# A change to a kernel

A Trainium2 kernel in Tile. Each change is traced through the code before it is run; then its result is given, and at the end why.

## The inputs

From the reference program:

~~~python
D_MODEL = 1024
BATCH = 1
SEQ = 512
DEPTH = 1
N_POOL_GROUPS = 4
POOL_GROUP_DIM = 128
POOL_WIDTH = N_POOL_GROUPS * POOL_GROUP_DIM
POOL_WINDOWS = (2, 4, 8, 16)
ATT_HEADS = 4
ATT_QK_DIM = 64
ATT_V_DIM = 2 * ATT_QK_DIM
ATT_QK_WIDTH = ATT_HEADS * 2 * ATT_QK_DIM
ATT_WIDTH = ATT_HEADS * ATT_V_DIM
Q_BLOCK = 128
REC_HEADS = 4
REC_K_DIM = 128
REC_V_DIM = 128
REC_K_WIDTH = REC_HEADS * REC_K_DIM
REC_WIDTH = REC_HEADS * REC_V_DIM
REC_CHUNK = 64
N_BRANCHES = 3
FFN_HIDDEN = ((math.ceil(8 * D_MODEL / 3) + 255) // 256) * 256
NORM_EPS = 1e-6
IN_SIZES = (
    POOL_WIDTH,
    ATT_QK_WIDTH, ATT_QK_WIDTH, ATT_WIDTH,
    REC_K_WIDTH, REC_K_WIDTH, REC_K_WIDTH,
    REC_WIDTH, REC_WIDTH,
    N_BRANCHES * D_MODEL,
)
IN_COLS = (POOL_WIDTH + 2 * ATT_QK_WIDTH + ATT_WIDTH + 3 * REC_K_WIDTH
           + 2 * REC_WIDTH + N_BRANCHES * D_MODEL)
kernel_name = "hybrid_pool_diffattn_hgrn2_encoder"
_drawn_inputs = setup_inputs
def setup_inputs(seed: int = 0) -> dict:
    key = jax.random.key(seed)
    ks = jax.random.split(key, 21)
    f32 = jnp.float32
    nrm = lambda k, shape: jax.random.normal(k, shape, f32)
    return {
        "x": nrm(ks[0], (BATCH, SEQ, D_MODEL)),
        "norm1_g": 1.0 + 0.02 * nrm(ks[1], (DEPTH, D_MODEL)),
        "w_in": nrm(ks[2], (DEPTH, D_MODEL, IN_COLS)) * D_MODEL ** -0.5,
        "pool_w": nrm(ks[3], (DEPTH, N_POOL_GROUPS, POOL_GROUP_DIM, POOL_GROUP_DIM)) * POOL_GROUP_DIM ** -0.5,
        "pool_scale": 1.0 + 0.1 * nrm(ks[4], (DEPTH, POOL_WIDTH)),
        "lam_q1": 0.1 * nrm(ks[5], (DEPTH, ATT_QK_DIM)),
        "lam_k1": 0.1 * nrm(ks[6], (DEPTH, ATT_QK_DIM)),
        "lam_q2": 0.1 * nrm(ks[7], (DEPTH, ATT_QK_DIM)),
        "lam_k2": 0.1 * nrm(ks[8], (DEPTH, ATT_QK_DIM)),
        "diff_norm_g": 1.0 + 0.02 * nrm(ks[9], (DEPTH, ATT_V_DIM)),
        "hgrn_lb": 0.5 * nrm(ks[10], (2, DEPTH, REC_K_WIDTH)),
        "hgrn_norm_g": 1.0 + 0.02 * nrm(ks[11], (DEPTH, REC_V_DIM)),
        "w_up_pool": nrm(ks[12], (DEPTH, POOL_WIDTH, D_MODEL)) * POOL_WIDTH ** -0.5,
        "w_up_attn": nrm(ks[13], (DEPTH, ATT_WIDTH, D_MODEL)) * ATT_WIDTH ** -0.5,
        "w_up_rec": nrm(ks[14], (DEPTH, REC_WIDTH, D_MODEL)) * REC_WIDTH ** -0.5,
        "w_out": nrm(ks[15], (DEPTH, D_MODEL, D_MODEL)) * D_MODEL ** -0.5,
        "norm2_g": 1.0 + 0.02 * nrm(ks[16], (DEPTH, D_MODEL)),
        "w_ffn_in": nrm(ks[17], (DEPTH, D_MODEL, 2 * FFN_HIDDEN)) * D_MODEL ** -0.5,
        "w_ffn_out": nrm(ks[18], (DEPTH, FFN_HIDDEN, D_MODEL)) * FFN_HIDDEN ** -0.5,
        "final_norm_g": 1.0 + 0.02 * nrm(ks[19], (D_MODEL,)),
    }
def setup_inputs(seed=0):
    import zlib
    import numpy as np
    out = dict(_drawn_inputs(seed))
    spreads = {}
    factors = {'lam_q1': 64.0,
     'lam_k2': 3.634,
     'diff_norm_g': 6.507,
     'hgrn_norm_g': 22.987,
     'norm2_g': 4.542,
     'final_norm_g': 8.061,
     'pool_scale': 3.42}
    for name, (base, spread) in spreads.items():
        noise = np.random.default_rng([zlib.crc32(name.encode()), seed]).standard_normal(out[name].shape)
        drawn = base * np.exp(spread * noise) if base else spread * noise
        out[name] = __import__('jax').numpy.asarray(drawn.astype(out[name].dtype))
    for name, factor in factors.items():
        out[name] = (out[name] * factor).astype(out[name].dtype)
    return out
~~~

## The kernel

This version passes the check below. Parts that the changes do not touch are left out, as marked.

~~~python
from contextlib import ExitStack, contextmanager
from itertools import islice
import numpy as np
import concourse.bass as bass
import concourse.tile as tile
from concourse import mybir
from concourse.masks import make_identity
from concourse._compat import with_exitstack
F32 = mybir.dt.float32
F32R = mybir.dt.float32r
U8 = mybir.dt.uint8
AF = mybir.ActivationFunctionType
ALU = mybir.AluOpType
PSUM = bass.MemoryType.PSUM
P = 128
S = 512
D = 1024
NB = S // P
KT = D // P
HEADS = 4
FFN = 2816
FT = FFN // P
EPS = 1e-6
WINDOWS = (2, 4, 8, 16)
LEVELS = (1, 2, 4, 8, 16, 32, 64)
OFF = {n: 512 * i for i, n in enumerate(("u", "aq", "ak", "av", "rq", "rf", "rb", "ri", "rg"))}
# ... lines 27 to 29 left out
class Pipe:
    def __init__(self):
        self.t = 0.0
        self.events = {}
    def mark(self, name):
        self.events[name] = self.t
    def run(self, streams):
        live = [[g, 0.0, None] for g in streams]
        while live:
# ... lines 39 to 42 left out
            free = [s for s in live if s[2] is None]
            assert free, [s[2] for s in live]
            s = next((s for s in free if s[1] <= self.t), None)
            if s is None:
# ... lines 47 to 50 left out
            except StopIteration:
                live = [o for o in live if o is not s]
                continue
            s[1] = self.t
            if y is not None and y[0] == "w":
                s[1] = self.t + y[1]
            elif y is not None:
                s[2] = y
@with_exitstack
def encoder_kernel(ctx: ExitStack, tc: tile.TileContext, x, norm1_g, w_in, pool_w, pool_scale,
                   lam_q1, lam_k1, lam_q2, lam_k2, diff_norm_g, hgrn_lb, hgrn_norm_g,
                   w_up_pool, w_up_attn, w_up_rec, w_out, norm2_g, w_ffn_in, w_ffn_out,
# ... lines 63 to 66 left out
    def pool(name, bufs=1, **kw):
        return tc.tile_pool(name=name, bufs=bufs, **kw)
    def mm(out_, lhsT, rhs, start, stop, chain=False):
        i = nc.tensor.matmul(out_, lhsT=lhsT, rhs=rhs, start=start, stop=stop, skip_group_check=chain)
        tc.keep_in_program_order(i)
        n = 1
        for d in rhs.shape[1:]:
            n *= d
        pipe.t += max(0.107, n * 0.0004167 + 0.002) if rhs.dtype == F32R else max(0.216, n * 0.001667 + 0.004)
# ... lines 76 to 78 left out
    def pad(where, nbytes, name):
        where.tile([P, nbytes // 4], F32, name=name, bufs=1)
    pad(ctx.enter_context(pool("top", side="right")), 192, "top")
    const = ctx.enter_context(pool("const"))
    wraw = ctx.enter_context(pool("wraw", 2))
    wsp = ctx.enter_context(pool("wsp", 3))
    small = ctx.enter_context(pool("small", 6))
    psum = ctx.enter_context(pool("psum", 3, space=PSUM))
    def bank(name, shape=(P, 512)):
        return psum.tile(list(shape), F32, name=name, bufs=2 if name == "tp" else 3)
    x2d = x[0]
# ... lines 90 to 96 stand in the diff
    nc.vector.memset(onesD, 1.0 / P)
    mhalf = const.tile([P, 8], F32, name="mhalf")
    nc.vector.memset(mhalf, -0.5)
    masks = const.tile([P, len(LEVELS), P], U8, name="masks")
    vecs = const.tile([14, P], F32, name="vecs")
    vcol = const.tile([P, 14], F32, name="vcol")
# ... lines 103 to 107 left out
    gain_r = vcol[:, 13:14]
    def pow_mhalf(dst, src):
        return nc.gpsimd.tensor_tensor(out=dst, in0=src, in1=mhalf[:, :src.shape[1]], op=ALU.pow).ins
    def rsqrt_eps(dst, mean):
        ms = small.tile([P, 8], F32, name="ms")[:, :mean.shape[1]]
        eng = nc.vector if mean.space == PSUM else nc.gpsimd
# ... lines 114 to 125 stand in the diff
            self.chunk, self.view, self.a, self.b, self.wpool = chunk, view, a, b, wpool
            chunk.left += 1
        def ready(self):
            return True
        def split(self):
            self.hi, self.lo = split_w(self.view(self.chunk.raw), self.a, self.b, self.wpool)
            self.chunk.left -= 1
    def split_w(view, a, b, wpool=None):
        hi = (wpool or wsp).tile([P, a, b], F32R, name="whi")
        lo = (wpool or wsp).tile([P, a, b], F32R, name="wlo")
        nc.scalar.copy(out=hi, in_=view)
        nc.vector.tensor_tensor(out=lo, in0=view, in1=hi.bitcast(F32), op=ALU.subtract)
        return hi, lo
    class Jobs:
        def __init__(self):
            self.jobs, self.chunks, self.parts = [], [], []
            self.i = self.c = self.p = 0
            self.held = 0
            self.loaded = None
        limit = 3
        def add(self, parts, body):
            self.jobs.append((parts, body))
            for p in parts:
                if p not in self.parts:
                    self.parts.append(p)
                if p.chunk not in self.chunks:
# ... lines 152 to 158 stand in the diff
                    self.c += 1
                    continue
                if self.p < len(self.parts):
                    p = self.parts[self.p]
                    if p.ready() and p.chunk.raw is not None and (p in need or p.wpool or self.held < self.limit):
                        p.split()
# ... lines 165 to 168 left out
        def stream(self, n):
            for parts, body in islice(self.jobs, self.i, self.i + n):
                self.i += 1
                self.pump(parts)
                yield from body(*parts)
                later = [p for ps, _ in self.jobs[self.i:self.i + 1] for p in ps]
                self.held -= sum(1 for p in parts if p not in later and not p.wpool)
                self.pump()
    jobs = Jobs()
    class PairChunk:
        def __init__(self, src1, src2):
            self.srcs, self.raw, self.left = (src1, src2), None, 0
            self.where = None
        def ready(self):
            return self.where is None or self.where in LAST
        def load(self):
            self.raw = (LAST[self.where] if self.where else wraw).tile([P, 2, KT, P], F32, name="raw")
            self.sums = None
            for c, src in enumerate(self.srcs):
                last = nc.sync.dma_start(out=self.raw[:, c], in_=src).ins
            return last
        def add(self):
            half = KT // 2 * P
            sums = self.sums = LAST["ws"].tile([P, 4, half], F32, name="sums", bufs=1)
            w11, w12 = strided(self.raw, 0, [[1, half]]), strided(self.raw, half, [[1, half]])
            nc.vector.tensor_tensor(out=strided(sums, 0, [[2 * half, 2], [1, half]]),
                                    in0=strided(self.raw, 0, [[3 * half, 2], [1, half]]),
                                    in1=strided(self.raw, 2 * half, [[0, 2], [1, half]]), op=ALU.add)
            nc.vector.tensor_tensor(out=sums[:, 3], in0=sums[:, 2], in1=w11, op=ALU.add)
            nc.vector.tensor_tensor(out=sums[:, 1], in0=sums[:, 3], in1=w12, op=ALU.add)
    @contextmanager
    def behind(after):
        with ExitStack() as st:
            for i in after:
                st.enter_context(tc.issue_after(i))
            yield
    class PairPart:
        wpool = None
        def __init__(self, chunk, which):
# ... lines 208 to 216 stand in the diff
            if self.which in (1, 2):
                if self.chunk.sums is None:
                    self.chunk.add()
                view = self.chunk.sums[:, 2:4] if self.which == 1 else self.chunk.sums[:, 0:2]
                hi = LAST["ws"].tile([P, 2, k * P], F32R, name="shi")
                nc.scalar.copy(out=hi, in_=view)
                lo = LAST["ws"].tile([P, 2, k * P], F32R, name="slo")
                nc.vector.tensor_tensor(out=lo, in0=view, in1=hi.bitcast(F32), op=ALU.subtract)
            elif self.which == 0:
                hi, lo = split_w(self.chunk.raw[:, 0], KT, P)
                hi, lo = (t.rearrange("p k c -> p (k c)").rearrange("p (n x) -> p n x", n=2) for t in (hi, lo))
            else:
                hi, lo = split_w(self.chunk.raw[:, 1, k:], k, P)
# ... lines 230 to 238 stand in the diff
        for i, (w, m) in enumerate(terms):
            for k in range(KT // 2):
                mm(ps, w[:, n, k, :], m[:, k, :], start and i == 0 and k == 0,
                   i == 2 and k == KT // 2 - 1, True)
                if k % 2:
                    yield
    class Forms:
        def __init__(self, hT):
            h, t = KT // 2, S // 2
            blocks = {n: tuple(x[:, a * h:a * h + h, b * t:b * t + t] for x in hT)
                      for n, a, b in (("r11", 0, 0), ("r12", 0, 1), ("r21", 1, 0), ("r22", 1, 1))}
            self.__dict__.update(blocks)
        def make(self, pool_, full, v):
            h, t = KT // 2, S // 2
            pad(pool_, 192, "forms_a")
            hi = pool_.tile([P, 4, h, t], F32R, name="fhi")
            lo = pool_.tile([P, 4, h, t], F32R, name="flo")
            f = {n: full[:, a * h:a * h + h, b * t:b * t + t]
                 for n, a, b in (("r11", 0, 0), ("r12", 0, 1), ("r21", 1, 0), ("r22", 1, 1))}
            v = [v[:, 2 * i:2 * i + 2].rearrange("p a (b t) -> p (a b) t", t=t) for i in range(4)]
            order = ("d", "n2", "n1", "n4")
            last = [None]
            def dve(form, **kw):
                with tc.issue_after(last[0]) if last[0] else ExitStack():
                    last[0] = form(**kw).ins
            def done(i):
                on_act = nc.scalar.copy(out=hi[:, i], in_=v[i]).ins
                setattr(self, order[i], (hi[:, i], lo[:, i]))
# ... lines 267 to 280 stand in the diff
        per = 1024 // nk
        for c in range(c0, c0 + ncols, step):
            n = min(step, c0 + ncols - c)
            ch = Chunk(v[:, :, c:c + n], nk, n)
            for j in range(0, n, per):
                yield Part(ch, lambda raw, j=j: raw[:, :, j:j + per], nk, per)
    def row_parts(w, kt0, nk, c0, wpool=None):
        v = w.rearrange("(kt p) c -> p kt c", p=P)
        for k in range(kt0, kt0 + nk, 4):
            n = min(4, kt0 + nk - k)
# ... lines 291 to 300 stand in the diff
        ws = slice(sub * P, sub * P + P)
        terms = [(part.hi, r[0]), (part.hi, r[1]), (part.lo, r[0])]
        if r_lo_last:
            terms[1:] = terms[:0:-1]
        for i, (w, m) in enumerate(terms):
            for k in range(nk):
                mm(ps[:, c], w[:, k, ws], m[:, k, c], i == 0 and k == 0, i == 2 and k == nk - 1)
                if k % 2:
                    yield
    def rows_mm(ps, a, bs, parts, per, ks=range(KT)):
        terms = [(a[0], "hi"), (a[1], "hi"), (a[0], "lo")]
        for i, (l, j) in enumerate(terms):
            for k in ks:
                mm(ps, l[:, k, bs], getattr(parts[k // per], j)[:, k % per, :],
                   i == 0 and k == 0, i == 2 and k == KT - 1)
                if k % 2:
                    yield
    def norm_rows(src, g_b, work, after=None):
        sq = work.tile([P, D], F32, name="hrow")
        ss = small.tile([P, 1], F32, name="ss")
        with tc.issue_after(after) if after is not None else ExitStack():
            nc.scalar.activation(out=sq, in_=src, func=AF.Square, scale=D ** -0.5, accum_out=ss)
        rstd = small.tile([P, 1], F32, name="rstd")
        on_pool = rsqrt_eps(rstd, ss)
        h = work.tile([P, D], F32, name="hrow")
        for half in range(2):
            cs = slice(half * 512, half * 512 + 512)
# ... lines 328 to 333 stand in the diff
        for j in range(4):
            c = half * 4 + j
            transpose(pt[:, j, :], h[:, c * P:(c + 1) * P], ident)
# ... lines 337 to 348 stand in the diff
    stY = ExitStack()
    yr = stY.enter_context(pool("yr", side="right"))
    hT = (hTp.tile([P, KT, S], F32R, name="hT_hi"), hTp.tile([P, KT, S], F32R, name="hT_lo"))
    w_in2 = w_in[0]
    w_cols = w_in2.rearrange("(kt p) c -> p kt c", p=P)
    st0 = ExitStack()
    xp = st0.enter_context(pool("xp", 4))
    xw = st0.enter_context(pool("xw", 3))
# ... lines 357 to 363 stand in the diff
        nc.sync.dma_start(out=t, in_=xblk[b])
        xt.append(t)
        if b >= 1:
            c = OFF[("rq", "rf", "rb")[b - 1]]
            t = xraw.tile([P, KT, P], F32, name="raw0")
            nc.sync.dma_start(out=t, in_=w_cols[:, :, c:c + P])
# ... lines 370 to 375 left out
    for i, l in enumerate((lam_q1, lam_k1, lam_q2, lam_k2)):
        nc.sync.dma_start(out=lam4[:, i, :], in_=l.broadcast_to([P, 64]))
    maskf = xg.tile([P, len(LEVELS), P], F32, name="maskf")
    nc.sync.dma_start(out=maskf, in_=c_masks)
    class First:
        wpool = None
    first = []
    def first_split(after):
        f = First()
        with tc.issue_after(after):
            f.hi, f.lo = split_w(first_raw[len(first)], KT, P)
        first.append(f)
    h01 = [norm_rows(xt[b], g_b, xw) for b in range(2)]
    on_act = []
    for b in range(2):
        where = ("tp", "rc")[b]
        rows_T(h01[b][0], hT, b, 0, h01[1][1], where)
        on_act.append(rows_T(h01[b][0], hT, b, 1, h01[1][1], where))
        if b == 0:
            first_split(on_act[0])
    h23 = [norm_rows(xt[b], g_b, xw, on_act[1])[0] for b in range(2, 4)]
    first_split(on_act[1])
    first_split(on_act[1])
    jobs.held = 3
    def small_vectors():
        vt = bank("tp")
        transpose(vt[:, 0:14], vecs, ident[0:14, 0:14])
        nc.vector.tensor_copy(out=vcol, in_=vt[:, 0:14])
        nc.vector.tensor_scalar(out=gain_a, in0=vcol[:, 12:13], scalar1=1.0 - (0.8 - 0.6), scalar2=None, op0=ALU.mult)
        raw_lb = vcol[:, 4:12]
        sm = xg.tile([P, 8], F32, name="sm")
        rs = xg.tile([P, 8], F32, name="rs")
        nc.vector.tensor_tensor(out=sm, in0=raw_lb, in1=raw_lb, op=ALU.subtract)
        nc.scalar.activation(out=sm, in_=sm, func=AF.Exp)
        nc.vector.reciprocal(out=rs, in_=sm)
        nc.vector.tensor_tensor(out=sm, in0=sm, in1=rs, op=ALU.mult)
        nc.vector.tensor_tensor(out=lb, in0=sm, in1=sm, op=ALU.subtract)
        nc.vector.tensor_scalar(out=om, in0=lb, scalar1=-1.0, scalar2=1.0, op0=ALU.mult, op1=ALU.add)
        lsum = xg.tile([P, 2], F32, name="lsum")
        ltmp = xg.tile([P, 64], F32, name="ltmp")
        for i in range(2):
            nc.vector.tensor_tensor_reduce(out=ltmp, in0=lam4[:, 2 * i, :], in1=lam4[:, 2 * i + 1, :], scale=1.0,
                                           scalar=0.0, op0=ALU.mult, op1=ALU.add, accum_out=lsum[:, i:i + 1])
        nc.scalar.activation(out=lsum, in_=lsum, func=AF.Exp)
        nc.vector.tensor_tensor(out=nlam, in0=lsum[:, 1:2], in1=lsum[:, 0:1], op=ALU.subtract)
        nc.vector.tensor_scalar(out=nlam, in0=nlam, scalar1=0.8 - 0.6, scalar2=None, op0=ALU.subtract)
# ... lines 422 to 433 stand in the diff
        sq = tmp.tile([P, S], F32, name="sqo", bufs=bufs)
        nc.scalar.activation(out=sq, in_=o_ps, func=AF.Square)
        nc.scalar.activation(out=og, in_=o_ps, func=AF.Copy, scale=gain)
        yield ("w", 1.3)
        sp = bank("tp")
        for b in range(NB):
            mm(sp[:, b:b + 1], sq[:, b * P:(b + 1) * P], onesD, True, True)
        r = small.tile([P, NB], F32, name="rso")
        if r0 is None:
            rsqrt_eps(r, sp[:, 0:NB])
        else:
            m = small.tile([P, NB], F32, name="mo")
            nc.vector.tensor_tensor(out=m, in0=sp[:, 0:NB], in1=r0, op=ALU.mult)
            nc.vector.tensor_tensor(out=m, in0=m, in1=r0, op=ALU.mult)
            nc.vector.tensor_scalar(out=m, in0=m, scalar1=EPS, scalar2=None, op0=ALU.add)
            pow_mhalf(r, m)
            nc.vector.tensor_tensor(out=r, in0=r, in1=r0, op=ALU.mult)
        yield ("w", 3.55)
        rb = bank("tp")
        for b in range(NB):
# ... lines 454 to 459 left out
    def gate_job(idx, dt):
        def body(part):
            ps = bank("mm")
            yield from cols_mm(ps, part, hT, KT)
# ... lines 464 to 467 left out
    def up_job(idx, dt, y, first, last_hl):
        def body(part):
            ps = bank("mm")
            yield from cols_mm(ps, part, y(), 4, dt % 2)
            sg = gate_sb.pop((idx, dt))
            if first:
                nc.vector.tensor_tensor(out=merged[:, dt, :], in0=ps, in1=sg, op=ALU.mult)
                return
            nc.vector.tensor_tensor(out=sg, in0=ps, in1=sg, op=ALU.mult)
            nc.vector.tensor_tensor(out=merged[:, dt, :], in0=merged[:, dt, :], in1=sg, op=ALU.add)
            if last_hl:
                hi, lo = last_hl()
                nc.scalar.copy(out=hi[:, dt, :], in_=merged[:, dt, :])
                nc.vector.tensor_tensor(out=lo[:, dt, :], in0=merged[:, dt, :],
                                        in1=hi[:, dt, :].bitcast(F32), op=ALU.subtract)
        return body
    class Branch:
        def __init__(self, idx, y, w_up, first=False, last_hl=None):
            self.idx, self.y, self.first, self.last_hl = idx, y, first, last_hl
            self.gates = col_parts(w_in2, KT, GATE0 + idx * D, D)
            self.ups = col_parts(w_up[0], 4, 0, D)
# ... lines 489 to 553 left out
        nc.scalar.copy(out=v_rec[:, b, cs], in_=ps)
# ... lines 555 to 564 left out
    def rec_scan(h):
# ... lines 566 to 571 left out
        pt = rh.tile([P, NB, S], F32, name="pt", bufs=3)
# ... lines 573 to 584 left out
        for b in range(NB):
            bs = slice(b * P, (b + 1) * P)
            mm(ps[:, b, :], kd[:, bs], q[:, bs], True, True)
        nc.scalar.copy(out=diag, in_=ps)
# ... lines 589 to 591 left out
        while n < 256:
            nb2 = S // (2 * n)
            ps = bank("rc", (P, NB, P))
            for b in range(NB):
                if n <= 64:
                    ks = kc[:, b * P:(b + 1) * P]
                    qs = strided(kq, b * P, [[2 * n, P // (2 * n)], [S + n, 2], [1, n]])
                else:
                    ks = kq[:, 2 + b % 2, b * P:(b + 1) * P]
# ... lines 601 to 643 left out
        nc.scalar.copy(out=y_rec[0][:, h, :], in_=og)
        nc.vector.tensor_tensor(out=y_rec[1][:, h, :], in0=og, in1=y_rec[0][:, h, :].bitcast(F32), op=ALU.subtract)
    cols = {n: col_parts(w_in2, KT, OFF[n] + P, 512 - P, P) for n in ("rq", "rf", "rb")}
# ... lines 647 to 658 left out
    for i, (cs, parts) in enumerate(vparts):
# ... lines 660 to 694 left out
        nc.scalar.copy(out=vh[:, b, cs], in_=ps)
        nc.vector.tensor_tensor(out=vl[:, b, cs], in0=ps, in1=vh[:, b, cs].bitcast(F32), op=ALU.subtract)
    def att_head(h):
# ... lines 698 to 701 left out
        at, (vh, vl), aT, y_attn = ATT["at"], ATT["v"], ATT["aT"], ATT["y"]
# ... lines 703 to 707 left out
        def scores(i):
            bs = slice(i * P, (i + 1) * P)
# ... lines 710 to 727 left out
        def turn(i):
            bs = slice(i * P, (i + 1) * P)
            p = probs.pop(i)
            pt = bank("tp", (P, NB, P))
# ... lines 732 to 759 left out
        nc.scalar.copy(out=y_attn[0][:, h, :], in_=og)
# ... lines 761 to 769 left out
    for i, (cs, parts) in enumerate(aparts):
# ... lines 771 to 805 left out
    def pool_mix():
        for g in range(4):
# ... lines 808 to 812 left out
            nc.vector.scalar_tensor_tensor(out=y[1][:, g, :], in0=ps, scalar=pscale[:, g:g + 1],
                                           in1=y[0][:, g, :].bitcast(F32), op0=ALU.mult, op1=ALU.subtract)
        mark("M")
    cols["u"] = col_parts(w_in2, KT, OFF["u"], 512)
    for g, win in enumerate(WINDOWS):
        jobs.add([next(cols["u"])], pool_job(g, win))
# ... lines 819 to 824 left out
    br_att = Branch(1, lambda: ATT["y"], w_up_attn, last_hl=lambda: LAST["m"])
# ... lines 826 to 831 left out
    def out_quarter_job(cs, first):
        def body(*parts):
            m, x2 = LAST["m"], LAST["x2"]
            pss = {}
            for b in range(3 if first else 0):
                pss[b] = bank("mm")[:, 0:256]
                yield from rows_mm(pss[b], m, slice(b * P, (b + 1) * P), parts, 4, range(KT - 2))
            for b in range(NB):
                ps = pss.get(b)
                if ps is None:
                    ps = bank("mm")[:, 0:256]
                yield from rows_mm(ps, m, slice(b * P, (b + 1) * P), parts, 4, range(KT - 2 if b in pss else 0, KT))
                nc.vector.tensor_tensor(out=x2[:, b, cs], in0=x2[:, b, cs], in1=ps, op=ALU.add)
        return body
    def out_last_job():
        def body(*parts):
            for b in range(NB):
                ps = bank("mm")
                yield from rows_mm(ps, LAST["m"], slice(b * P, (b + 1) * P), parts, 2)
                x2 = LAST["x2"]
                nc.vector.tensor_tensor(out=x2[:, b, 512:], in0=x2[:, b, 512:], in1=ps, op=ALU.add)
                OUT[b] = norm_rows(x2[:, b, :], OUT["g"], OUT["w"])[0]
                mark(f"N{b}")
        return body
    def norm2_stream():
        for b in range(NB):
            yield ("e", f"N{b}", 4.2)
            h = OUT.pop(b)
            rows_T(h, OUT["hT"], b, 0, full=OUT["full"])
# ... lines 861 to 867 stand in the diff
            return LAST["wp"].tile(*a, **k)
    out_parts = list(row_parts(w_out[0], 0, KT, 512, Late()))
    jobs.add(out_parts, out_last_job())
    FF = {}
    wf = w_ffn_in[0]
    def ffn_pair_evac(j, pg, pu):
        sl = FF["t"].tile([P, S], F32, name="silu")
        nc.scalar.activation(out=sl, in_=pg, func=AF.Silu)
        nc.vector.tensor_tensor(out=hid_of(j), in0=pu, in1=sl, op=ALU.mult)
    def hid_of(j):
        return FF["hid"][j // 8][:, j % 8, :]
    hid_parts = {}
    def hid_split(half, jp):
        if (half, jp) in hid_parts:
            return
        early = half == 0 and jp < 2
        hi, lo = ((LAST["ws"] if early else FF["hs"]).tile([P, 2, S], F32R, name=n)
                  for n in (("shi", "slo") if early else ("hhi", "hlo")))
        j = 2 * jp
        view = FF["hid"][j // 8][:, j % 8:j % 8 + 2, :]
        nc.scalar.copy(out=hi, in_=view)
        nc.vector.tensor_tensor(out=lo, in0=view, in1=hi.bitcast(F32), op=ALU.subtract)
        hid_parts[half, jp] = hi, lo
    def ffn_start_job(p1, u0, g0):
        yield ("e", "H1", 1.3)
        yield from pair_bodies[1][0](p1)
        FF["first"] = [bank("mm"), bank("rc")]
        yield from cols_mm(FF["first"][0], g0, OUT["hT"], KT, 0, 0, 256)
        yield ("e", "H3", 1.3)
        yield from cols_mm(FF["first"][0], g0, OUT["hT"], KT, 0, 256, 256, True)
        yield from cols_mm(FF["first"][1], u0, OUT["hT"], KT)
    class TilePart:
        wpool = None
        def __init__(self, chunk, c):
            self.chunk, self.c = chunk, c
            chunk.left += 1
        def ready(self):
            return True
        def split(self):
            self.hi, self.lo = split_w(self.chunk.raw[:, self.c], KT, P)
            self.chunk.left -= 1
    def ffn_cols(j):
        return [wf[:, o + j * P:o + (j + 1) * P].rearrange("(kt p) c -> p kt c", p=P) for o in (FFN, 0)]
    def ffn_pair_bodies(j):
        c = {}
        def first(part):
            f = FF["forms"]
            c["x"], c["zy"] = bank("mm")[:, 0:256], bank("rc")
            c["u"] = FF["t"].tile([P, S], F32, name="u")
            yield from product(c["x"], part, 0, f.r11, True)
            nc.scalar.copy(out=c["u"][:, 0:256], in_=c["x"])
            yield from product(c["zy"][:, 0:256], part, 1, f.r21, True)
        def second(part):
# ... lines 921 to 927 stand in the diff
                else:
                    yield from product(y, part, 0, f.n1, True)
                    nc.scalar.copy(out=c["g"], in_=y)
        def third(part):
# ... lines 932 to 941 stand in the diff
            nc.scalar.activation(out=c["sl"][:, 0:256], in_=c["x"], func=AF.Silu, scale=-1.0)
            nc.vector.tensor_tensor(out=hid_of(j), in0=c["sl"], in1=c["u"], op=ALU.mult)
            if j == FT - 1:
                for jp in range(2):
# ... lines 946 to 952 stand in the diff
    jobs.add([pairs[1][0], u0, g0], ffn_start_job)
    n_out = len(jobs.jobs)
    for j in range(1, FT):
        for i in range(0 if j > 1 else 1, 4):
            jobs.add([pairs[j][i]], pair_bodies[j][i])
    n_ffn = len(jobs.jobs)
# ... lines 959 to 971 stand in the diff
            w = 512 if half == 0 else 256
            cs = slice(half * 512 + q * w, half * 512 + (q + 1) * w)
            nc.vector.tensor_tensor(out=x2[:, b, cs], in0=x2[:, b, cs], in1=acc[:, q * w:(q + 1) * w], op=ALU.add)
            junk = FF["t"].tile([P, S], F32, name="silu")
            nc.scalar.activation(out=junk[:, 0:w], in_=x2[:, b, cs], func=AF.Square, scale=D ** -0.5,
# ... lines 977 to 989 stand in the diff
        nc.sync.dma_start(out=outb[b][:, 512:], in_=x2[:, b, 512:])
    def ffn_out_job(half, jp):
        def body(part):
            if jp == 0:
                names = ("rc", "rc", "rc", "tp") if half == 0 else ("mm", "mm", "mm", "tp")
                FF.setdefault("acc", {})[half] = [bank(n) for n in names]
            for ahead in range(half * NPC + jp, min(half * NPC + jp + 3, 2 * NPC)):
                hid_split(*divmod(ahead, NPC))
            for b in range(NB):
                ffn_out_step(half, b, jp, part, FF["acc"][half][b])
                if half == 0 and jp == NPC - 1:
                    ffn_out_evac(0, b)
                yield
# ... lines 1003 to 1010 stand in the diff
        ps = list(row_parts(w_ffn_out[0], 0, FT, half * 512))
        n = NPC if half == 0 else NPC - TAIL
        for jp in range(n):
            jobs.add([ps[jp]], ffn_out_job(half, jp))
        if half:
            jobs.add(ps[n:], ffn_tail_job)
    pipe.run([rec_scan(h) for h in range(HEADS)] + [jobs.stream(n_rec)])
    stR.close()
    mp = stA.enter_context(pool("mp"))
    merged = mp.tile([P, KT, S], F32, name="merged")
    ya = stA.enter_context(pool("ya"))
    with ExitStack() as st:
# ... lines 1023 to 1027 left out
        ATT["v"] = (ap1.tile([P, NB, 512], F32R, name="va_hi"), ap1.tile([P, NB, 512], F32R, name="va_lo"))
        ATT["aT"] = (ap1.tile([P, NB, S], F32R, name="aT_hi"), ap1.tile([P, NB, S], F32R, name="aT_lo"))
        pipe.run([att_head(h) for h in range(HEADS)] + [jobs.stream(n_att - n_rec)])
    stY.close()
    stX = ExitStack()
    LAST["x2"] = stX.enter_context(pool("x2p", side="right")).tile([P, NB, D], F32, name="x2")
    nc.sync.dma_start(out=LAST["x2"], in_=x2d.rearrange("(b p) d -> p b d", p=P))
    with ExitStack() as st:
# ... lines 1036 to 1040 left out
        POOL["rc"] = pp.tile([P, 4, S], F32, name="rcnt")
        nc.sync.dma_start(out=POOL["rc"], in_=c_rcnt.rearrange("o g t -> o (g t)").broadcast_to([P, 4 * S])
                            .rearrange("p (g t) -> p g t", g=4))
        pipe.run([pool_mix(), jobs.stream(n_pool - n_att)])
    stM = ExitStack()
    pad(stM.enter_context(pool("m_a", side="right")), 192, "m_a")
# ... lines 1047 to 1052 stand in the diff
    pad(h2p, 192, "h2_a")
    OUT["hT"] = (h2p.tile([P, KT, S], F32R, name="h2_hi"), h2p.tile([P, KT, S], F32R, name="h2_lo"))
    pad(h2p, 64, "h2_b")
    fp = ctx.enter_context(pool("fp"))
    FF["stats"] = fp.tile([P, 64], F32, name="stats")
    hp = ctx.enter_context(pool("hp"))
    full = OUT["full"] = hp.tile([P, KT, S], F32, name="hid")
    FF["t"] = ctx.enter_context(pool("ft", 2))
    with ExitStack() as st:
        OUT["w"] = st.enter_context(pool("nw", 2))
        OUT["g"] = st.enter_context(pool("ng")).tile([P, D], F32, name="g2b")
        nc.sync.dma_start(out=OUT["g"], in_=norm2_g.broadcast_to([P, D]))
        LAST["pl"] = st.enter_context(pool("pl"))
        FF["forms"] = Forms(OUT["hT"])
        pipe.run([norm2_stream(), jobs.stream(n_out - n_last)])
    stM.close()
    hp2 = ctx.enter_context(pool("hp2", 2))
    LAST["ws"] = ctx.enter_context(pool("wss", 2))
    with ExitStack() as st:
# ... lines 1072 to 1079 stand in the diff
    nc.sync.dma_start(out=FF["g"], in_=final_norm_g.rearrange("(o d) -> o d", o=1).broadcast_to([P, D]))
    FF["hs"] = ctx.enter_context(pool("hs", 3))
    pipe.run([jobs.stream(len(jobs.jobs) - n_ffn)])
    stX.close()
_INS = ["x", "norm1_g", "w_in", "pool_w", "pool_scale", "lam_q1", "lam_k1", "lam_q2", "lam_k2",
        "diff_norm_g", "hgrn_lb", "hgrn_norm_g", "w_up_pool", "w_up_attn", "w_up_rec", "w_out",
        "norm2_g", "w_ffn_in", "w_ffn_out", "final_norm_g"]
_OUTS = [((1, S, D), "float32")]
def _shape_constants():
    i = np.arange(P)
    s, t = i[:, None], i[None, :]
    masks = np.stack([((s // (2 * n)) == (t // (2 * n))) & ((s // n) != (t // n)) for n in LEVELS], axis=1)
# ... lines 1092 to 1096 left out
    for w in WINDOWS:
        lo = np.clip(t - w // 2, 0, S - 1)
        hi = np.clip(t + w // 2 - 1, 0, S - 1)
        rc.append(1.0 / (hi - lo + 1))
    return {"c_masks": masks.astype(np.float32), "c_dist": dist.astype(np.float32),
            "c_rcnt": np.stack(rc)[None].astype(np.float32)}
def kernel(**inputs):
# ... lines 1104 to 1106 left out
    from concourse import mybir as _mybir
    from concourse.bass_utils import run_bass_kernel_spmd as _run
# ... lines 1109 to 1115 left out
    for i, (shape, dtype) in enumerate(_OUTS):
# ... lines 1117 to 1123 left out
~~~

## The check

Each version is built for the chip and then run in the instruction-level simulator with its race detector on. The run must end, and the outputs must be finite and agree with the reference within bounds. A version can fail by a data race, a semaphore race, a deadlock, NaN or inf, wrong values, a read of memory that it has not written, or a refusal by the build. The simulator fills memory that was never written with NaN and refuses most reads of bytes that still belong to an earlier tile. Tile gives a tile its slot at its first write; tiles of one tag take their slots in the order in which the code first writes them, while other ready work may be reordered; a deadlock over slots is found when the kernel is built.

## Change 1, to the kernel above

~~~diff
--- before.py
+++ after.py
@@ -90,7 +90,7 @@
     xblk = x2d.rearrange("(b p) d -> b p d", p=P)
     warm = const.tile([P, 1], F32, name="warm")
     nc.vector.memset(warm, 0.0)
-    nc.scalar.activation(out=warm, in_=warm, func=AF.Exp)
+    warmed = nc.scalar.activation(out=warm, in_=warm, func=AF.Exp).ins
     ident = const.tile([P, P], F32, name="ident")
     make_identity(nc, ident)
     onesD = const.tile([P, 1], F32, name="onesD")
@@ -114,12 +114,12 @@
         eng.tensor_scalar(out=ms, in0=mean, scalar1=1.0, scalar2=EPS, op0=ALU.mult, op1=ALU.add)
         return pow_mhalf(dst, ms)
     class Chunk:
-        def __init__(self, src, a, b):
-            self.src, self.a, self.b, self.raw, self.left = src, a, b, None, 0
+        def __init__(self, src, a, b, where=None):
+            self.src, self.a, self.b, self.raw, self.left, self.where = src, a, b, None, 0, where
         def ready(self):
-            return True
+            return self.where is None or self.where in LAST
         def load(self):
-            self.raw = wraw.tile([P, self.a, self.b], F32, name="raw")
+            self.raw = (LAST[self.where] if self.where else wraw).tile([P, self.a, self.b], F32, name="raw")
             return nc.sync.dma_start(out=self.raw, in_=self.src).ins
     class Part:
         def __init__(self, chunk, view, a, b, wpool=None):
@@ -152,7 +152,7 @@
                     self.chunks.append(p.chunk)
         def pump(self, need=()):
             while True:
-                live = [c for c in self.chunks[:self.c] if c.left]
+                live = [c for c in self.chunks[:self.c] if c.left and not c.where]
                 if self.c < len(self.chunks) and len(live) < 2 and self.chunks[self.c].ready():
                     with tc.issue_after(self.loaded) if self.loaded else ExitStack():
                         self.loaded = self.chunks[self.c].load()
@@ -208,9 +208,10 @@
             self.chunk, self.which = chunk, which
             chunk.left += 1
         def ready(self):
-            return self.which in (0, 3) or "ws" in LAST
+            after = self.chunk.after[self.which]
+            return (after is None or after in FF) and (self.which in (0, 3) or "ws" in LAST)
         def split(self):
-            with behind(FF["forms"].last) if self.chunk.behind else ExitStack():
+            with behind(FF.get(self.chunk.after[self.which], ())):
                 self.sums_and_split()
         def sums_and_split(self):
             k = KT // 2
@@ -230,9 +231,9 @@
                 hi, lo = (t.rearrange("p k c -> p (k c)").rearrange("p (n x) -> p n x", n=1) for t in (hi, lo))
             self.hi, self.lo = (t.rearrange("p n (k c) -> p n k c", c=P) for t in (hi, lo))
             self.chunk.left -= 1
-    def pair_parts(src1, src2, behind=False):
+    def pair_parts(src1, src2, after=(None,) * 4):
         ch = PairChunk(src1, src2)
-        ch.behind = behind
+        ch.after = after
         return [PairPart(ch, i) for i in range(4)]
     def product(ps, part, n, r, start):
         terms = [(part.hi, r[0]), (part.hi, r[1]), (part.lo, r[0])]
@@ -267,14 +268,14 @@
                 dve(tt, out=lo[:, i], in0=v[i], in1=hi[:, i].bitcast(F32), op=ALU.subtract)
                 return on_act, last[0]
             tt, stt = nc.vector.tensor_tensor, nc.vector.scalar_tensor_tensor
-            dve(tt, out=v[2], in0=f["r11"], in1=f["r12"], op=ALU.subtract)
             dve(tt, out=v[0], in0=f["r22"], in1=f["r12"], op=ALU.subtract)
             dve(stt, out=v[1], in0=v[0], scalar=-1.0, in1=f["r11"], op0=ALU.mult, op1=ALU.subtract)
-            done(2)
+            dve(tt, out=v[2], in0=f["r11"], in1=f["r12"], op=ALU.subtract)
+            done(1)
+            FF["forms_mid"] = done(2)
             dve(stt, out=v[3], in0=v[1], scalar=-1.0, in1=f["r21"], op0=ALU.mult, op1=ALU.subtract)
-            self.last = done(1)
             done(0)
-            self.end = done(3)
+            FF["forms_end"] = done(3)
     def col_parts(w, nk, c0, ncols, step=None):
         v = w.rearrange("(kt p) c -> p kt c", p=P)
         step = step or 2048 // nk
@@ -291,10 +292,10 @@
             ch = Chunk(v[:, k:k + n, c0:c0 + 512], n, 512)
             for j in range(0, n, 2):
                 yield Part(ch, lambda raw, j=j: raw[:, j:j + 2, :], 2, 512, wpool)
-    def quarter_parts(w, c0, n):
+    def quarter_parts(w, c0, n, where=None):
         v = w.rearrange("(kt p) c -> p kt c", p=P)
         for c in range(0, n, 256):
-            ch = Chunk(v[:, :, c0 + c:c0 + c + 256], KT, 256)
+            ch = Chunk(v[:, :, c0 + c:c0 + c + 256], KT, 256, where if c == 0 else None)
             yield slice(c, c + 256), [Part(ch, lambda raw, j=j: raw[:, j:j + 4, :], 4, 256) for j in (0, 4)]
     def cols_mm(ps, part, r, nk, sub=0, lo_col=0, n=512, r_lo_last=False):
         c = slice(lo_col, lo_col + n)
@@ -328,6 +329,7 @@
             on_dve = nc.vector.scalar_tensor_tensor(out=h[:, cs], in0=src[:, cs], scalar=rstd, in1=g_b[:, cs],
                                                     op0=ALU.mult, op1=ALU.mult).ins
         return h, on_dve
+    LAST = {}
     def rows_T(h, hT, b, half, after=None, where="tp", full=None):
         hi, lo = hT
         pt = bank(where, (P, 4, P))
@@ -337,12 +339,13 @@
         ks = slice(half * 4, half * 4 + 4)
         bs = slice(b * P, (b + 1) * P)
         on_act = nc.scalar.copy(out=hi[:, ks, bs], in_=pt).ins
-        with tc.issue_after(after) if after is not None else ExitStack():
-            nc.vector.tensor_tensor(out=lo[:, ks, bs], in0=pt, in1=hi[:, ks, bs].bitcast(F32), op=ALU.subtract)
         if full is not None:
             nc.scalar.copy(out=full[:, ks, bs], in_=pt)
+        with tc.issue_after(after) if after is not None else ExitStack():
+            LAST["hT_lo"] = nc.vector.tensor_tensor(out=lo[:, ks, bs], in0=pt, in1=hi[:, ks, bs].bitcast(F32),
+                                                    op=ALU.subtract).ins
+        LAST["hT_hi"] = on_act
         return on_act
-    LAST = {}
     stA = ExitStack()
     gp = stA.enter_context(pool("gp", 4))
     hTp = stA.enter_context(pool("hTp"))
@@ -357,7 +360,8 @@
     xg = st0.enter_context(pool("xg"))
     xraw = st0.enter_context(pool("xraw", 3))
     g_b = xg.tile([P, D], F32, name="g1b")
-    nc.scalar.dma_start(out=g_b, in_=norm1_g.broadcast_to([P, D]))
+    with tc.issue_after(warmed):
+        nc.scalar.dma_start(out=g_b, in_=norm1_g.broadcast_to([P, D]))
     xt, first_raw = [], []
     for b in range(NB):
         t = xp.tile([P, D], F32, name="xin")
@@ -422,12 +426,13 @@
     ps0 = [bank("mm") for _ in range(3)]
     for i in range(3):
         for n, _ in enumerate(cols_mm(ps0[i], first[i], hT, KT, 0, 0, 256)):
-            if (i, n) in ((0, 11), (2, 3)):
-                b = 2 if i == 0 else 3
+            if (i, n) in ((1, 5), (2, 5)):
+                b = 1 + i
                 rows_T(h23[b - 2], hT, b, 0)
                 rows_T(h23[b - 2], hT, b, 1)
-    small_vectors()
-    nc.vector.tensor_copy(out=masks, in_=maskf)
+    with tc.issue_after(LAST["hT_lo"]):
+        small_vectors()
+        nc.vector.tensor_copy(out=masks, in_=maskf)
     st0.close()
     def head_norm(o_ps, tmp, gain, r0=None, bufs=2):
         og = tmp.tile([P, S], F32, name="og", bufs=bufs)
@@ -861,7 +866,7 @@
             yield ("w", 0.3)
             rows_T(h, OUT["hT"], b, 1, full=OUT["full"])
             mark(f"H{b}")
-    for cs, parts in quarter_parts(w_out[0], 0, 512):
+    for cs, parts in quarter_parts(w_out[0], 0, 512, "wx"):
         jobs.add(parts, out_quarter_job(cs, cs.start == 0))
     class Late:
         def tile(self, *a, **k):
@@ -921,7 +926,7 @@
             f = FF["forms"]
             y = c["y"] = c["zy"][:, 256:]
             c["g"] = FF["t"].tile([P, S // 2], F32, name="g2")
-            for n in ("y", "x") if j == 1 else ("x", "y"):
+            for n in ("x", "y"):
                 if n == "x":
                     yield from product(c["x"], part, 1, f.n2, False)
                     nc.scalar.copy(out=c["u"][:, 256:], in_=c["x"])
@@ -932,10 +937,15 @@
             f = FF["forms"]
             c["sl"] = FF["t"].tile([P, S], F32, name="silu")
             yield from product(c["x"], part, 0, f.d, False)
-            nc.vector.tensor_tensor(out=c["g"], in0=c["x"], in1=c["g"], op=ALU.add)
+            on_dve = nc.vector.tensor_tensor(out=c["g"], in0=c["x"], in1=c["g"], op=ALU.add).ins
+            if j == 1:
+                FF["g1"] = (on_dve,)
             nc.scalar.activation(out=c["sl"][:, 256:], in_=c["g"], func=AF.Silu, scale=-1.0)
             yield from product(c["y"], part, 1, f.r22, False)
             nc.vector.tensor_tensor(out=c["u"], in0=c["u"], in1=c["zy"], op=ALU.add)
+            if j == 1:
+                with behind(FF["forms_end"][:1] + FF["g1"]):
+                    ffn_pair_evac(0, *FF["first"])
         def fourth(part):
             f = FF["forms"]
             yield from product(c["x"], part, 0, f.n4, False)
@@ -946,7 +956,8 @@
                     hid_split(0, jp)
         return first, second, third, fourth
     pair_bodies = {j: ffn_pair_bodies(j) for j in range(1, FT)}
-    pairs = {j: pair_parts(*ffn_cols(j), j in (2, 3)) for j in range(1, FT)}
+    after = {1: (None, None, "forms_mid", "forms_mid"), 2: ("g1",) * 4, 3: ("g1",) * 4}
+    pairs = {j: pair_parts(*ffn_cols(j), after.get(j, (None,) * 4)) for j in range(1, FT)}
     plain = PairChunk(*ffn_cols(0))
     plain.where = "pl"
     u0, g0 = TilePart(plain, 0), TilePart(plain, 1)
@@ -959,13 +970,14 @@
     outb = out[0].rearrange("(b p) d -> b p d", p=P)
     NPC = FT // 2
     TAIL = 2
-    def ffn_out_step(half, b, jp, part, acc):
+    def ffn_out_step(half, b, jp, part, acc, cols=slice(0, 512)):
         t = hid_parts[half, jp]
         bs = slice(b * P, (b + 1) * P)
         for kk in range(2):
             k = 2 * jp + kk
             for i, (a, j) in enumerate([(0, "hi"), (1, "hi"), (0, "lo")]):
-                mm(acc, t[a][:, kk, bs], getattr(part, j)[:, kk, :], k == 0 and i == 0, k == FT - 1 and i == 2)
+                mm(acc[:, cols], t[a][:, kk, bs], getattr(part, j)[:, kk, cols], k == 0 and i == 0,
+                   k == FT - 1 and i == 2, True)
     def ffn_out_evac(half, b):
         x2, stats, acc = LAST["x2"], FF["stats"], FF["acc"][half][b]
         for q in range(1 if half == 0 else 2):
@@ -977,13 +989,14 @@
                                  accum_out=stats[:, 3 * b + half + q:3 * b + half + q + 1])
             nc.vector.tensor_tensor(out=x2[:, b, cs], in0=x2[:, b, cs], in1=FF["g"][:, cs], op=ALU.mult)
         if half == 0:
+            nc.vector.tensor_scalar(out=stats[:, 3 * b:3 * b + 1], in0=stats[:, 3 * b:3 * b + 1], scalar1=1.0,
+                                    scalar2=EPS, op0=ALU.mult, op1=ALU.add)
             return
-        ss = small.tile([P, 2], F32, name="ss2")
-        nc.gpsimd.tensor_tensor(out=ss[:, 0:1], in0=stats[:, 3 * b:3 * b + 1], in1=stats[:, 3 * b + 1:3 * b + 2],
-                                op=ALU.add)
-        nc.gpsimd.tensor_tensor(out=ss[:, 1:2], in0=ss[:, 0:1], in1=stats[:, 3 * b + 2:3 * b + 3], op=ALU.add)
+        ms = small.tile([P, 1], F32, name="ss2")
+        nc.vector.scalar_tensor_tensor(out=ms, in0=stats[:, 3 * b + 1:3 * b + 2], scalar=stats[:, 3 * b:3 * b + 1],
+                                       in1=stats[:, 3 * b + 2:3 * b + 3], op0=ALU.add, op1=ALU.add)
         rstd = small.tile([P, 1], F32, name="rstd")
-        rsqrt_eps(rstd, ss[:, 1:2])
+        pow_mhalf(rstd, ms)
         nc.scalar.activation(out=x2[:, b, 0:512], in_=x2[:, b, 0:512], func=AF.Copy, scale=rstd)
         nc.scalar.dma_start(out=outb[b][:, 0:512], in_=x2[:, b, 0:512])
         nc.vector.tensor_scalar(out=x2[:, b, 512:], in0=x2[:, b, 512:], scalar1=rstd, scalar2=None, op0=ALU.mult)
@@ -1003,8 +1016,9 @@
         return body
     def ffn_tail_job(*parts):
         for b in range(NB):
-            for i, p in enumerate(parts):
-                ffn_out_step(1, b, NPC - TAIL + i, p, FF["acc"][1][b])
+            for cs in ((slice(0, 512),) if b < NB - 1 else (slice(0, 256), slice(256, 512))):
+                for i, p in enumerate(parts):
+                    ffn_out_step(1, b, NPC - TAIL + i, p, FF["acc"][1][b], cs)
             ffn_out_evac(1, b)
             yield
     for half in range(2):
@@ -1047,6 +1061,7 @@
     mhp = stM.enter_context(pool("mhp", side="right"))
     LAST["m"] = (mhp.tile([P, KT, S], F32R, name="m_hi"), mhp.tile([P, KT, S], F32R, name="m_lo"))
     LAST["wp"] = stM.enter_context(pool("wop", 4, side="right"))
+    LAST["wx"] = stA.enter_context(pool("wx"))
     pipe.run([jobs.stream(n_last - n_pool)])
     stA.close()
     h2p = ctx.enter_context(pool("h2p"))
@@ -1072,8 +1087,8 @@
         sums = hp2.tile([P, KT, S], F32, name="hid2")
         FF["forms"].make(st.enter_context(pool("forms")), full, sums)
         FF["hid"] = [p.tile([P, 8, S], F32, name=n) for p, n in ((hp2, "hid2"), (hp, "hid"), (hp2, "hid2"))]
-        with behind(FF["forms"].end):
-            ffn_pair_evac(0, *FF["first"])
+        with behind(FF["forms_end"]):
+            pairs[2][1].chunk.add()
         jobs.limit = 4
         pipe.run([jobs.stream(n_ffn - n_out)])
     FF["g"] = ctx.enter_context(pool("gf")).tile([P, D], F32, name="gfb")
~~~

### Trace

1. The diff, hunk by hunk, in its order.
 - `warmed` names the Exp warm-up; the `g_b` DMA is queued behind it on the scalar queue.
 - `Chunk` gains `where`: it loads from `LAST[where]`, tag "raw".
 - `pump` leaves chunks with `where` out of `live`.
 - `PairPart.ready` and `split` use `chunk.after[which]`, a key of `FF`; `pair_parts` takes a 4-tuple.
 - `Forms.make` is reordered and sets `FF["forms_mid"]` and `FF["forms_end"]`.
 - `quarter_parts` gives the first quarter `where="wx"`.
 - `LAST = {}` moves up; `rows_T` copies `full` before `lo` and records `hT_lo`, `hT_hi`.
 - `rows_T` for b=2,3 moves to (1,5) and (2,5); `small_vectors` goes behind `hT_lo`.
 - The second body takes order x, y for every j; the third body sets `FF["g1"]` and evacuates pair 0 for j == 1.
 - `ffn_out_step` takes `cols`; the stats arithmetic is rewritten; the tail splits its last block in two.
 - Pool "wx" is opened on `stA`.
 - After `make`, `pairs[2][1].chunk.add()` replaces the evacuation of pair 0; it touches pool "wss", tag "sums".

2. Warm-up and `g_b`: both are on the scalar engine and `warmed` is traced first, so the edge points backward. Closed.

3. `where="wx"`: who fills `LAST["wx"]` before the load? It is set just before `pipe.run([jobs.stream(n_last - n_pool)])`. Until then `ready()` is False, so the chunk pump waits at that chunk, and later chunks wait with it. The jobs up to `n_pool` come earlier in the list and their chunks precede it, so they load. The quarter jobs are added after `br_att` and use `LAST["m"]` and "wp", set just before, so they are not in the earlier streams by what is printed. `stA.close()` follows that stream, with both parts split by then. Space: one tile [128, 8, 256] fp32 is 8 KiB per partition; no total can be formed from the printed lines.

4. `rows_T`: `full` is read from `pt` by ScalarE and `lo` from `pt` by VectorE. They share one bank; the Trainium skill's PSUM page makes overlapping reads by two engines an error, but Tile tracks the bank and orders them. `hi` is written before `lo` reads it. Closed.

5. Moved transposes: are hT columns 256 onward read before b=2,3 are written? The `ps0` loop calls `cols_mm(ps0[i], first[i], hT, KT, 0, 0, 256)`, columns 0 to 255 only. At (1,5) b=2 and at (2,5) b=3 are written, inside the loop: each call yields 3 × 4 = 12 times, so n=5 occurs. Closed.

6. `Forms.make`: v[0] = r22 − r12; v[1] from v[0] and r11; v[2] = r11 − r12; `done(1)`, `done(2)`; v[3] from v[1] and r21; `done(0)`, `done(3)`. Every input is made first. `dve` chains each on the previous. Values are as before.

7. "g1": can a needed split find its part not ready? Pair 1's jobs are parts 1, 2, 3 (second, third, fourth). The third body sets `FF["g1"]`; pairs[2][0] is needed only after the fourth. "forms_mid" is set in `make`, before the stream that needs pairs[1][2]. Closed.

8. Evacuation of pair 0 moved into the third body: banks `FF["first"]` are one "mm" and one "rc". For pair 1, `c["x"]` is "mm" and `c["zy"]` is "rc"; with three slots each, nothing else in the second or third body allocates a bank. `hid_of(0)` lies in hid2, allocated as `FF["hid"][0]` after `make`; it is a new tile of `hp2` with 2 slots. Closed.

9. Statistics: half 0 gives ms0 + EPS; half 1 adds `stats[3b+1] + stats[3b] + stats[3b+2]`, then `pow_mhalf`. The sum equals the old mean plus EPS. The [P,1] scalar is written before by VectorE under Tile's ordering. The tail: in the last block, columns 0–255 run k = 18..21, then 256–511; start was at k = 0 over the whole bank, so later matmuls accumulate on set bits. Closed.

10. `pairs[2][1].chunk.add()`: is pair 2's raw loaded there? After `ffn_start_job`, the stream's last `pump()` sees live = [pair 1's chunk] with `left` 3 (the plain chunk has `where`). 1 < 2 and pair 2's chunk has `where` None, so it loads. `self.raw` exists, and `self.sums` is None from `load`. Closed.

11. The same call: which slot does it take? `sums = self.sums = LAST["ws"].tile([P, 4, half], F32, name="sums", bufs=1)`: one slot for the tag. Has pair 1 made its sums already? Pair 1 part 1 needs `"ws" in LAST`, and `LAST["ws"]` is opened after the `n_out` stream has ended. `pump` runs only from `stream`, and none runs between that pool and this call. So pair 1's `sums` is still unmade, and pair 2's tile is sums number 1.

12. First trip of the next stream: `pump([pairs[1][1]])` reaches pairs[1][1], finds `self.chunk.sums is None` and calls `add()`. That allocates sums number 2 in the same single slot. Its first write needs number 1 released, after every accessor of number 1. Those accessors include the reads `nc.scalar.copy(out=hi, in_=view)` and the `lo` subtraction in the splits of pairs[2][1] and pairs[2][2].

13. Can the scheduler run those reads first? They write "shi" and "slo" in "wss", 2 slots per tag. Writing order: shi 1 = pair 1 part 1, shi 2 = pair 1 part 2, shi 3 = pair 2 part 1, shi 4 = pair 2 part 2. Shi 3 needs shi 1 written, read and released. Shi 1 is a copy of a view of sums number 2. So sums 2 waits for the release of sums 1, which waits for shi 3, which waits for shi 1, which waits for sums 2. The loop closes with no way round. In addition, pair 2's splits carry an edge behind "g1", which the third body of pair 1 produces after matmuls on shi 1.

14. Does any line break the cycle? `bufs=1` stands in the call, as the pad and `bank` calls set their own count. `self.sums` is kept per chunk, so pair 1 does not reuse pair 2's tile. Pair 3's sums would come later still. Nothing breaks it.

15. Weighing: the other hunks close on printed lines, apart from the space of "wx", which cannot be totalled. The early `add()` for pair 2 takes the only "sums" slot ahead of pair 1, and the wait cycle holds on every schedule. The forecast is a slot deadlock, found while the kernel is built.

Verdict before the run: it deadlocks (chance of passing: 4 in 100).

### Result

The version deadlocked.

~~~text
DeadlockException: Deadlock detected!
Tile raw_4903 (needed by I-4904, InstDMACopy from kernel.py::188) is waiting for a slot of tag 'raw' (without tag= or offset=, a tile's tag is its name) of pool 'wraw' (bufs=2); all of that tag's slots are held by raw_4406, raw_4420.
Tile sums_4887 (needed by I-4888, InstTensorTensor from kernel.py::194) is waiting for a slot of tag 'sums' (without tag= or offset=, a tile's tag is its name) of pool 'wss' (bufs=1); all of that tag's slots are held by sums_4883.
If the tiles on a line above must be live at the same time, raise bufs= for their tag or give some of them another tag.
  line 1134, in kernel: with _tile.TileContext(nc, schedule_with_timeline_sim=True) as tc:
~~~

## Trying a fix

Steps 11 to 13 found this fault. `sums_4887`, needed at `kernel.py::194`, is pair 1's tile of pool 'wss', and `sums_4883` is pair 2's, holding the only slot (bufs=1). `raw_4903` waits likewise, while `raw_4406` and `raw_4420` are held in 'wraw'. Pair 1 must write its sums first.

~~~diff
--- before.py
+++ after.py
@@ -1088,4 +1088,5 @@
         FF["forms"].make(st.enter_context(pool("forms")), full, sums)
         FF["hid"] = [p.tile([P, 8, S], F32, name=n) for p, n in ((hp2, "hid2"), (hp, "hid"), (hp2, "hid2"))]
+        pairs[1][1].chunk.add()
         with behind(FF["forms_end"]):
             pairs[2][1].chunk.add()
~~~

Pair 1 now takes the slot first. Its readers write shi and slo tiles 1 and 2, whose slots are free, so none waits for pair 2's sums; those wait only for that release. Part 1's split finds `sums` set and adds nothing twice, and no space is added. Pair 2's write is traced before pair 1's reads, but other ready work may pass it. The space of "wx" and the moved evacuation of pair 0 remain the main risks. Chance of passing: 85 in 100.

The patched version passed the check.

The run confirms that the slot deadlock is gone and that "wx" and the moved evacuation of pair 0 pass together; no hunk was tested alone, and the patched version was not run on a chip. The patch cures the fault. Pair 2's `add()` stays early in the code but waits for pair 1's readers. "Those wait only for that release" is too strong: pair 2's sums also wait for the load of pair 2's raw tile and stand behind `FF["forms_end"]`. Neither of these needs pair 2's sums, so no cycle arises. "Pair 1 must write its sums first" holds only for one slot: `bufs=2` is another place, its space untested.

## Why change 1 failed

The deciding rule, from the message and the code: with `bufs=1`, a second tile waits for all accessors of the first, so no access of the first tile may depend on anything that needs the second. In the kernel before the change, `sums_and_split` made sums only on demand, in job order, so each pair's sum splits were traced before the next pair's `add()`.

On a chip. The build stops while the instructions are being ordered, so no program exists and nothing reaches a chip.

The trace in hindsight. The forecast was right. Steps 11 to 13 decided it.

Step 10 is likely false on timing: "the stream's last `pump()` sees live = [pair 1's chunk]", "so it loads". The likely id of pair 2's raw, `raw_4420`, is 463 below `sums_4883`, while only `make` and a few tiles lie between that pump and the call. It was likely loaded earlier; the conclusion that `self.raw` exists stands.

Step 3 is false where it says that the quarter jobs use "wp": `quarter_parts` gives its parts no `wpool`, so they split into `wsp`, and "wp" serves `Late`, whose parts go to `out_last_job`. Its claims on which stream runs the quarter jobs, and that both parts are split before `stA.close()`, rest on left-out lines, as the assignment of `n_last` is not printed. The patched version keeps "wx", so the doubts on its space and order are settled for the check. The runs showed no second fault.

To carry over. When a change hoists the first write of a tile with `bufs=1`, list the tag's tiles in the new order of first writes, and check that no access of the hoisted tile depends on work that needs a later tile of that tag.
